# A change to a kernel

A Trainium2 kernel in raw Bass. Each change is traced through the code before it is run; then its result is given, and at the end why.

## The inputs

From the reference program:

~~~python
D_MODEL = 1024
BATCH = 1
SEQ = 512
DEPTH = 2
N_MEM = 256
N_EVEN = (DEPTH + 1) // 2
N_ODD = DEPTH // 2
ALPHA = (2.0 * DEPTH) ** 0.25
BETA = (8.0 * DEPTH) ** -0.25
LN_EPS = 1e-5
NEG = -1e30
POOL_WIDTH = D_MODEL // 2
POOL_WINDOWS = (2, 4, 8, 16)
POOL_GROUP = POOL_WIDTH // len(POOL_WINDOWS)
NSA_HEADS = 8
NSA_KV_HEADS = 2
NSA_HEAD_DIM = (D_MODEL // 2) // NSA_HEADS
NSA_GROUP = NSA_HEADS // NSA_KV_HEADS
CMP_BLOCK = 32
CMP_STRIDE = 16
SEL_BLOCK = 64
SEL_COUNT = 16
WINDOW = 512
Q_BLOCK = 128
N_BRANCH = 3
FORCE_SCORE = 1e4
ROPE_THETA = 500000.0
ROT_DIM = NSA_HEAD_DIM // 4
Q_WIDTH = NSA_HEADS * NSA_HEAD_DIM
KV_WIDTH = NSA_KV_HEADS * NSA_HEAD_DIM
GATE_WIDTH = NSA_HEADS * N_BRANCH
EVEN_SPLITS = (POOL_WIDTH, Q_WIDTH, GATE_WIDTH) + (KV_WIDTH,) * (2 * N_BRANCH)
EVEN_IN_WIDTH = sum(EVEN_SPLITS)
RNN_WIDTH = 1280
RNN_BLOCKS = 10
RNN_BLOCK_W = RNN_WIDTH // RNN_BLOCKS
CONV_WIDTH = 4
LRU_C = 8.0
X_HEADS = 4
X_HEAD_DIM = D_MODEL // X_HEADS
~~~

The reference program's inputs, by name, type and shape:

~~~text
x: float32 [1, 512, 1024]
mem: float32 [1, 256, 1024]
positions: int32 [1, 512]
e_w_in: float32 [1, 1024, 1816]
e_pool_w: float32 [1, 4, 128, 128]
e_pool_scale: float32 [1, 512]
e_cmp_pos_k: float32 [1, 32, 64]
e_cmp_pos_v: float32 [1, 32, 64]
e_cmp_wk: float32 [1, 2048, 64]
e_cmp_wv: float32 [1, 2048, 64]
e_w_out: float32 [1, 1024, 1024]
o_w_in: float32 [1, 1024, 2560]
o_conv_w: float32 [1, 4, 1280]
o_conv_b: float32 [1, 1280]
o_wa: float32 [1, 10, 128, 128]
o_ba: float32 [1, 1280]
o_wx: float32 [1, 10, 128, 128]
o_bx: float32 [1, 1280]
o_lambda: float32 [1, 1280]
o_w_out: float32 [1, 1280, 1024]
x_wq: float32 [2, 1024, 1024]
x_wkv: float32 [2, 1024, 2048]
x_wo: float32 [2, 1024, 1024]
f_w_up: float32 [2, 1024, 5632]
f_w_down: float32 [2, 2816, 1024]
ln_g: float32 [2, 3, 1024]
ln_b: float32 [2, 3, 1024]
~~~

## The kernel

This version passes the check below. Parts that the changes do not touch are left out, as marked.

~~~python
from contextlib import ExitStack
import numpy as np
import concourse.bass as bass
from concourse import mybir
F32 = mybir.dt.float32
F32R = mybir.dt.float32r
BF16 = mybir.dt.bfloat16
I32 = mybir.dt.int32
ALU = mybir.AluOpType
ACT = mybir.ActivationFunctionType
AX = mybir.AxisListType
P = 128
D = 1024
KT = D // P
SEQ = 512
TT = SEQ // P
MEM = 256
MT = MEM // P
# ... lines 19 to 23 left out
HEADS, KV_HEADS, HD = 8, 2, 64
GROUP = HEADS // KV_HEADS
GATES = HEADS * 3
CMP_BLOCK, CMP_STRIDE = 32, 16
NCMP = (SEQ - CMP_BLOCK) // CMP_STRIDE + 1
ROT = HD // 4
HALF = ROT // 2
RNN = 1280
RT = RNN // P
X_HEADS, X_HD = 4, D // 4
FFN = 2816
FT = FFN // P
PAD = 16
CONV = 4
COLS = 512
BANK = 512
# ... lines 40 to 49 left out
V_POSK, V_POSV = 0, CMP_BLOCK
# ... lines 51 to 61 left out
def shape_constants():
# ... lines 63 to 66 left out
    for g, w in enumerate(WINDOWS):
        c[:, C_PINV + g * PAD:C_PINV + (g + 1) * PAD] = 1.0 / np.minimum(np.arange(PAD) + 1, w)
    c[:, C_INVF:C_INVF + HALF] = np.float32(500000.0) ** (-np.arange(HALF, dtype=np.float32) * np.float32(2.0) / np.float32(ROT))
# ... lines 70 to 72 left out
        c[:, C_CMASK + t * 32:C_CMASK + (t + 1) * 32] = np.where(ends[None, :] <= tok[:, None], 0.0, NEG)
        c[:, C_ROWOK + t] = tok >= CMP_BLOCK - 1
    row = np.arange(P)
    c[:, C_SEL:C_SEL + KT] = row[:, None] % KT == np.arange(KT)
    c[:, C_LOW] = row // KT % 2
    c[:, C_LOW + 1] = 1 - 2 * c[:, C_LOW]
    return c
# ... lines 80 to 86 stand in the diff
    for l in range(DEPTH):
        if l:
            g += [("oin0", KT, 4, 0), ("oin1", KT, 4, 0), ("ra0", 0, 4, 0), ("ia0", 0, 4, 0)]
            g += [("oin2", KT, 4, 0), ("ra1", 0, 4, 0), ("ia1", 0, 4, 0)]
            g += [("oin3", KT, 4, 0), ("ra2", 0, 4, 0), ("oin4", KT, 4, 0)]
            g += [("oout0", RT, 0, 4), ("oout1", RT, 0, 4)]
        g += [(f"ln{l}0_0", 0, 4, 4), (f"ln{l}0_1", 0, 4, 4)]
        g += [(f"q{l}_0", KT, 4, 0), (f"q{l}_1", KT, 4, 0), (f"xattn{l}", 0, 0, 0)]
        g += [(f"xo{l}_0", 0, 4, 4), (f"xo{l}_1", 0, 4, 4)]
        g += [(f"wo{l}_0", KT, 0, 4), (f"wo{l}_1", KT, 0, 4)]
        if l == 0:
            g += [("k1_0", KT, 4, 0), ("k1_1", KT, 4, 0)]
        g += [(f"ln{l}1_0", 0, 4, 4), (f"ln{l}1_1", 0, 4, 4)]
        g += [(f"up{l}_{n}", KT, 2, 2) for n in range(FT // 2)]
        g += [(f"dn{l}_0", FT, 0, 4), (f"dn{l}_1", FT, 0, 4)]
        if l == 0:
            g += [("v1_0", KT, 2, 0), ("v1_1", KT, 2, 0)]
            g += [("ln02_0", 0, 4, 4), ("ln02_1", 0, 4, 4)]
    return g
PLAN = plan_groups()
INDEX = {name: i for i, (name, _, _, _) in enumerate(PLAN)}
CHUNK0 = {name: sum(k for _, k, _, _ in PLAN[:i]) for name, i in INDEX.items()}
ACT_BEFORE = {name: sum(a for _, _, a, _ in PLAN[:i]) for name, i in INDEX.items()}
# ... lines 110 to 116 left out
BRANCHES = ("sel", "win", "cmp")
UNIT_HEADS = [8, 4, 2, 2]
UNITS = [u for qb in range(TT) for u in
# ... lines 120 to 124 left out
def unit_blocks(u):
    qb, b, _, heads = UNITS[u]
    return [(kb, r) for kb in range(1 if b == "cmp" else qb + 1) for r in range(heads)]
PT_BEFORE = [sum((len(unit_blocks(v)) + 3) // 4 for v in range(u)) for u in range(len(UNITS) + 1)]
def hybrid_trunk(nc, a, out):
    ctx = ExitStack()
    with ctx:
        def at(name, shape, dt, offset):
            return nc.alloc_sbuf_tensor_at(name, shape, dt, offset=offset)
# ... lines 134 to 146 left out
        v_mem, o_v = place("v_mem", [P, MT, D], F32)
# ... lines 148 to 157 left out
        weight, _ = place("weight", [P, 2, HEADS], F32)
        gates, _ = place("gates", [P, TT, GATES], F32)
        kcT, _ = place("kcT", [P, KV_HEADS, NCMP], F32)
        vc_tok, _ = place("vc_tok", [NCMP, KV_HEADS * HD], F32)
        trig, _ = place("trig", [P, 2, TT + 1, HALF], F32)
        lru_c, _ = place("lru_c", [P, 2, RT], F32)
        bias_sel, _ = place("bias_sel", [2 * KT, KT], F32R)
        ln_g, o_ln = place("ln_g", [P, D], F32)
        ln_b, _ = place("ln_b", [P, D], F32)
        bias_raw, _ = place("bias_raw", [2 * KT, P], F32)
        bias_hi, _ = place("bias_hi", [2 * KT, P], F32R)
        bias_rows, _ = place("bias_rows", [2 * KT, P], F32R)
        cur[0] = o_ln + 10 * 2 * P * 4
        m0 = cur[0]
        mem_hi, _ = place("mem_hi", [P, KT, MEM], F32R)
        mem_lo, _ = place("mem_lo", [P, KT, MEM], F32R)
        G = cur[0]
# ... lines 175 to 199 stand in the diff
        rows_ps = at("rows_ps", [4, P], F32, G + 9216)
        rows_rg = at("rows_rg", [V_END - V_CONVW, P], F32, G + 9728)
        pos_i = at("pos_i", [P, TT + 1], I32, G + 16384)
        pos_f = at("pos_f", [P, TT + 1], F32, G + 16416)
        ang = at("ang", [P, 4, (TT + 1) * HALF], F32, G + 16448)
        q_x = at("q_x", [P, KT, SEQ], F32, G)
        px = at("px", [P, 2, X_HEADS, MEM], F32, G + 16384)
        pxT = at("pxT", [P, MT, X_HEADS, SEQ], F32, G + 24576)
        silu = at("silu", [P, 2, SEQ], F32, o_v)
        gf = at("gf", [P, 2, SEQ], F32, o_v + 4096)
# ... lines 210 to 226 left out
        ps = ctx.enter_context(nc.psum_tensor("ps", [P, 8, BANK], F32))
        def sem(name):
            return ctx.enter_context(nc.semaphore(name))
        w_landed = [sem(f"w_landed{i}") for i in range(RING)]
        s_x = [sem(f"s_x{t}") for t in range(TT)]
        s_consts, s_mem, s_rows, s_pos = sem("s_consts"), sem("s_mem"), sem("s_rows"), sem("s_pos")
        s_cmpw, s_poolw, s_lnp, s_wgates, s_posb = sem("s_cmpw"), sem("s_poolw"), sem("s_lnp"), sem("s_wgates"), sem("s_posb")
        s_out = sem("s_out")
        w_rounded, w_split, w_used = sem("w_rounded"), sem("w_split"), sem("w_used")
        filled = sem("filled")
        evac_a, evac_d = sem("evac_a"), sem("evac_d")
        a_chain, d_chain = sem("a_chain"), sem("d_chain")
# ... lines 239 to 244 stand in the diff
        x_scored, x_maxed, x_exped, x_scaled = sem("x_scored"), sem("x_maxed"), sem("x_exped"), sem("x_scaled")
        x_turned, xpt_d, xpt_a = sem("x_turned"), sem("xpt_d"), sem("xpt_a")
        ln_var, ln_sd, ln_coef, x_ready = sem("ln_var"), sem("ln_sd"), sem("ln_coef"), sem("x_ready")
        tile_turned, x_whole, x_whole_pool = sem("tile_turned"), sem("x_whole"), sem("x_whole_pool")
        bias_ready = sem("bias_ready")
        g_hi_ready, g_ready = sem("g_hi_ready"), sem("g_ready")
        conv_ready, ta_ready, m2_ready, mult_ready, h_ready = sem("conv_ready"), sem("ta_ready"), sem("m2_ready"), sem("mult_ready"), sem("h_ready")
        y_full, y_hi_ready, y_ready = sem("y_full"), sem("y_hi_ready"), sem("y_ready")
        sp_ready, sp_exp, lru_ready, pads_ready, keep_ready = sem("sp_ready"), sem("sp_exp"), sem("lru_ready"), sem("pads_ready"), sem("keep_ready")
# ... lines 254 to 300 left out
        def _(sp):
# ... lines 302 to 345 left out
            sp.wait_ge(filled, TURNED["ra2"])
# ... lines 347 to 362 left out
        def _(pool):
            for half in (0, 1):
                pool.dma_start(rows_posk[:, half, :], a["e_cmp_pos_k"][0]).then_inc(s_rows, 16)
                pool.dma_start(rows_posv[:, half, :], a["e_cmp_pos_v"][0]).then_inc(s_rows, 16)
# ... lines 367 to 371 left out
            for c in range(len(CHUNKS)):
                s, n = c % RING, WIDTH[c]
                pool.wait_ge(w_rounded, c + 1)
                nc.gpsimd.tensor_tensor(w_lo[:, s, :n], w_raw[:, s, :n], w_hi[:, s, :n].bitcast(F32),
                                        ALU.subtract).then_inc(w_split, 1)
# ... lines 377 to 380 left out
        def group_filled(eng, name):
            if PLAN[INDEX[name]][1]:
                eng.wait_ge(w_used, CHUNK0[name] + PLAN[INDEX[name]][1])
            else:
                eng.wait_ge(filled, TURNED[name])
        def probs_of(u, r):
            n = unit_width(u)
# ... lines 388 to 393 stand in the diff
        def quarter(p):
            return p.rearrange("p (k s) -> p k s", s=P)
        @block.tensor
        def _(pe):
            def begin(name):
                i = INDEX[name]
                if i >= 2:
                    before = PLAN[i - 2][0]
                    evacuated(before)
                return 4 * (i % 2)
            def evacuated(name):
                if ACT_AFTER[name]:
                    pe.wait_ge(evac_a, ACT_AFTER[name])
                if DVE_AFTER[name]:
                    pe.wait_ge(evac_d, DVE_AFTER[name])
            def passes(outp, k, steps, w, x, w_first):
                for n, (i, j) in enumerate(((0, 0), (0, 1), (1, 0))):
# ... lines 411 to 414 left out
            def turn(out_, in_, n=P):
                return nc.tensor.transpose(out_, in_, ident[0:n, 0:n])
            def turn_tokens(name, tok, tiles):
                b0 = begin(name)
# ... lines 419 to 421 left out
                last.then_inc(filled, 1)
            fm = (fm_hi, fm_lo)
            mem = (mem_hi, mem_lo)
            def product(name, act, tokens, feature_major, col0=(0, P, 2 * P, 3 * P), ready=None, order=None):
                b0, steps = begin(name), PLAN[INDEX[name]][1]
# ... lines 427 to 450 left out
            b0 = begin("small")
            pe.wait_ge(s_rows, 16 * 10)
            turn(ps[:, b0, V_POSK:V_POSK + CMP_BLOCK], rows_posk[:, :, :].rearrange("l a d -> l (a d)"), CMP_BLOCK)
            turn(ps[:, b0, V_POSV:V_POSV + CMP_BLOCK], rows_posv[:, :, :].rearrange("l a d -> l (a d)"), CMP_BLOCK)
            turn(ps[:, b0, V_PSCALE:V_PSCALE + 4], rows_ps[:, :], 4)
            turn(ps[:, b0, V_CONVW:V_END], rows_rg[:, :], V_END - V_CONVW).then_inc(filled, 1)
# ... lines 457 to 460 left out
            product("ein1", fm, SEQ, False)
            product("ein2", fm, SEQ, False)
            product("ein3", fm, SEQ, True, (0, GATES, GATES + P))
            product("k0_0", mem, MEM, True)
            b0 = begin("mix")
            pe.wait_ge(s_poolw, 16)
            pe.wait_ge(pooled_ready, 4)
# ... lines 468 to 479 stand in the diff
                for g in range(KV_HEADS):
                    for t in range(TT):
                        last = turn(ps[:, b0 + 2 * b + g, t * P:(t + 1) * P],
                                    kdup[:, b, t, g, :, :].rearrange("p a d -> p (a d)"))
            last.then_inc(filled, 1)
            b0 = begin("cmp")
            pe.wait_ge(rawpos_ready, 4)
            pe.wait_ge(s_cmpw, 64)
            for n in (0, 1):
                for g in range(KV_HEADS):
                    half = slice(g * HD, (g + 1) * HD)
                    for l in range(CMP_BLOCK):
                        src = raw_pos[half, n, l // CMP_STRIDE, l:l + (NCMP - 1) * CMP_STRIDE + 1:CMP_STRIDE]
                        nc.tensor.matmul(ps[0:NCMP, b0 + g, n * HD:(n + 1) * HD], src, cmp_w[half, n, l, :],
                                         start=(l == 0), stop=(l == CMP_BLOCK - 1))
            for t in range(TT):
                last = turn(ps[:, b0 + 2, t * GATES:(t + 1) * GATES], gateT[:, t * P:(t + 1) * P], GATES)
            last.then_inc(filled, 1)
            product("k0_1", mem, MEM, True)
            b0 = begin("tkc")
            pe.wait_ge(kcdup_ready, 1)
            for g in range(KV_HEADS):
                last = turn(ps[:, b0 + g, 0:NCMP], kc_dup[:, g, :, :].rearrange("p a d -> p (a d)"), NCMP)
            last.then_inc(filled, 1)
            evacuated("tkc")
            pe.wait_ge(tables_ready, 3)
            def scores(u):
                qb, b, h0, heads = UNITS[u]
                b0 = 2 * (u % 2)
                if b == "cmp":
                    for i in (0, 1):
                        nc.tensor.matmul(ps[:, b0 + i, 0:P].rearrange("p (r n) -> p r n", n=32)[:, :, 0:NCMP], ident_b[:, :],
# ... lines 512 to 527 stand in the diff
            def turn_probs(u):
                qb, b, h0, heads = UNITS[u]
                pe.wait_ge(exped, u + 1)
                blocks = unit_blocks(u)
                n = NCMP if b == "cmp" else P
                for j in range(0, len(blocks), 4):
                    i = PT_BEFORE[u] + j // 4
                    if i >= 2:
                        pe.wait_ge(pt_d, i - 1)
                    for jj, (kb, r) in enumerate(blocks[j:j + 4]):
                        p = probs_of(u, r)[:, kb * P:kb * P + n]
                        last = nc.tensor.matmul(ps[0:n, 4 + i % 2, jj * P:(jj + 1) * P], p, ident, start=True, stop=True,
                                                is_transpose=True if n == P else None)
                    last.then_inc(turned, 1)
            def weigh(u):
                qb, b, h0, heads = UNITS[u]
# ... lines 544 to 547 left out
                for r in range(heads):
                    g = (h0 + r) // GROUP
                    mine = [(i, kb) for i, (kb, rr) in enumerate(blocks) if rr == r]
                    for i, kb in mine:
                        if b == "cmp":
                            p, v = probsT[0:NCMP, u % 2, i, :], vc_tok[:, g * HD:(g + 1) * HD]
                        else:
                            c0 = 256 * BRANCHES.index(b) + P + g * HD
# ... lines 556 to 567 left out
            b0 = 4 * (INDEX["to"] % 2)
# ... lines 569 to 571 left out
            last.then_inc(filled, 1)
# ... lines 573 to 576 left out
            for l in range(DEPTH):
                if l:
                    def recurrence_gates(n):
# ... lines 580 to 582 left out
                        for i, kind in enumerate(("ra", "ia")):
                            b0 = begin(f"{kind}{n}") if (n, i) != (2, 1) else b0 + tiles
# ... lines 585 to 587 left out
                            if (n, i) != (2, 0):
                                last.then_inc(filled, 1)
# ... lines 590 to 600 left out
                def turn_normed(i):
                    v = 3 * l + i
                    pe.wait_ge(bias_ready, v + 1)
                    for t in range(TT):
                        if t % 2 == 0:
                            b0 = begin(f"ln{l}{i}_{t // 2}")
                        pe.wait_ge(x_ready, TT * v + t + 1)
                        for half in (0, 1):
                            dst = ps[:, b0 + 2 * (t % 2) + half, :]
                            for kk in range(4):
                                k = 4 * half + kk
                                nc.tensor.matmul(dst[:, kk * P:(kk + 1) * P], x_res[:, t, k * P:(k + 1) * P], ident,
                                                 start=(kk == 0), stop=False, is_transpose=True, skip_group_check=True)
                            last = nc.tensor.matmul(dst.rearrange("p (k s) -> p k s", s=P), bias_rows[:, :],
                                                    bias_sel[:, 4 * half:4 * half + 4].unsqueeze(2).to_broadcast([2 * KT, 4, P]),
                                                    start=False, stop=True, skip_group_check=True)
                        last.then_inc(tile_turned, 1)
                    evacuated(f"ln{l}{i}_1")
# ... lines 619 to 628 stand in the diff
                def x_scores_again(u):
                    pe.wait_ge(x_exped, l * TT + u - 1)
                    x_scores(u, range(X_HEADS)).then_inc(x_scored, 1)
                def x_turn(u):
                    pe.wait_ge(x_scaled, l * TT + u + 1)
                    if u >= 2:
# ... lines 635 to 641 stand in the diff
                    pe.wait_ge(xpt_a, l * TT + u + 1)
                def x_weigh(b0, j, r, t0, t1):
                    for m in range(MT):
                        c0 = r * X_HD + (j % 2) * P
                        last = nc.tensor.matmul(ps[:, b0 + j, t0 * P:t1 * P], v_mem[:, m, c0:c0 + P], pxT[:, m, r, t0 * P:t1 * P],
                                                start=(m == 0), stop=(m == MT - 1))
                    return last
                evacuated(f"q{l}_0")
                x_scores(0, (0, 1))
                x_scores(1, (0, 1))
                evacuated(f"q{l}_1")
                x_scores(0, (2, 3)).then_inc(x_scored, 1)
                x_scores(1, (2, 3)).then_inc(x_scored, 1)
                x_scores_again(2)
                x_turn(0)
                x_scores_again(3)
                x_turn(1)
# ... lines 659 to 674 stand in the diff
                if l == 0:
                    product("k1_0", mem, MEM, True)
                    product("k1_1", mem, MEM, True)
                turn_normed(1)
                for n in range(FT // 2):
                    product(f"up{l}_{n}", fm, SEQ, True)
                product(f"dn{l}_0", (g_hi, g_lo), SEQ, False, ready=lambda k: pe.wait_ge(g_ready, l * FT + k + 1))
                product(f"dn{l}_1", (g_hi, g_lo), SEQ, False)
                if l == 0:
                    product("v1_0", mem, MEM, False)
                    product("v1_1", mem, MEM, False)
                    turn_normed(2)
        @block.scalar
        def _(act):
# ... lines 689 to 694 left out
            def round_weights(last):
                for c in range(rounded[0], min(last, len(CHUNKS))):
# ... lines 697 to 700 left out
                    nc.scalar.activation(w_hi[:, s, :n], w_raw[:, s, :n], ACT.Copy).then_inc(w_rounded, 1)
# ... lines 702 to 705 left out
            def filled_by(name):
                round_weights(CHUNK0[name] + PLAN[INDEX[name]][1] + RING - 1)
                group_filled(act, name)
# ... lines 709 to 712 left out
            def copy_turned(name, hi, j):
                nc.scalar.activation(fm_target(hi, name, j), quarter(bank(name, j)), ACT.Copy).then_inc(evac_a, 1)
            def keys_evac(l, n):
                filled_by(f"k{l}_{n}")
                for j in range(4):
                    nc.scalar.activation(k_mem[:, 4 * n + j, :], bank(f"k{l}_{n}", j)[:, :MEM], ACT.Copy).then_inc(evac_a, 1)
            for name in ("x0", "x1"):
                group_filled(act, name)
                for j in range(4):
                    copy_turned(name, fm_hi, j)
            filled_by("small")
            nc.scalar.activation(chan[:, :], bank("small", 0)[:, 0:V_END], ACT.Copy).then_inc(evac_a, 1)
# ... lines 725 to 727 left out
            act.wait_ge(sp_ready, 1)
            nc.scalar.activation(lru_c[:, 1, :], lru_c[:, 0, :], ACT.Exp).then_inc(sp_exp, 1)
            act.wait_ge(pads_ready, 1)
            filled_by("ein0")
            for j in range(4):
                nc.scalar.activation(pool_in[:, j, PAD:], bank("ein0", j), ACT.Copy).then_inc(evac_a, 1)
# ... lines 734 to 743 stand in the diff
                nc.scalar.activation(raw_cmp[:, n, :], bank("ein3", 1 + n), ACT.Copy).then_inc(evac_a, 1)
            keys_evac(0, 0)
            filled_by("mix")
# ... lines 747 to 758 stand in the diff
            nc.scalar.activation(kc_tok[:, :, :], cmp_banks[:, :, 0:HD], ACT.Copy).then_inc(evac_a, 1)
            nc.scalar.activation(vc_tok[:, :].rearrange("n (g d) -> n g d", d=HD), cmp_banks[:, :, HD:2 * HD], ACT.Copy).then_inc(evac_a, 1)
            nc.scalar.activation(gates[:, :, :].rearrange("p t c -> p (t c)"), bank("cmp", 2)[:, 0:TT * GATES], ACT.Copy).then_inc(evac_a, 1)
            keys_evac(0, 1)
            filled_by("tkc")
            for g in range(KV_HEADS):
                nc.scalar.activation(kcT[:, g, :], bank("tkc", g)[:, 0:NCMP], ACT.Copy).then_inc(evac_a, 1)
            def exps(u):
                qb, b, h0, heads = UNITS[u]
                act.wait_ge(maxed, u + 1)
                for r in range(heads):
                    hh = h0 + r
                    n, c0 = NCMP if b == "cmp" else (qb + 1) * P, r // 2 * unit_width(u)
                    last = nc.scalar.activation(probs_of(u, r)[:, :n], ps[:, 2 * (u % 2) + hh % 2, c0:c0 + n], ACT.Exp,
# ... lines 773 to 779 left out
            for t in range(TT):
                nc.scalar.activation(fm_hi[:, 4:8, t * P:(t + 1) * P], quarter(bank("to", t)), ACT.Copy).then_inc(evac_a, 1)
            def values_evac(l):
                for n in (0, 1):
                    filled_by(f"v{l}_{n}")
                    for m in range(MT):
                        nc.scalar.activation(v_mem[:, m, 512 * n:512 * (n + 1)], bank(f"v{l}_{n}", m), ACT.Copy).then_inc(evac_a, 1)
            def norm(l, i, spread):
# ... lines 788 to 793 left out
                for t in range(TT):
# ... lines 795 to 799 left out
                    nc.scalar.activation(x_res[:, t, :], x_res[:, t, :], ACT.Copy, scale=lnc[:, 2, t:t + 1]).then_inc(x_ready, 1)
# ... lines 801 to 809 left out
            for l in range(DEPTH):
                if l:
                    def gelus(n):
                        first, tiles, name = GATE_SETS[n]
                        filled_by(name)
                        for j in range(tiles):
                            nc.scalar.activation(gelu[:, first + j, :], bank(name, j), ACT.Gelu_apprx_tanh).then_inc(evac_a, 1)
                    def y_rounded(n, meanwhile):
                        first, tiles, _ = GATE_SETS[n]
                        for j in range(tiles):
                            i = sum(s[1] for s in GATE_SETS[:n]) + j
                            act.wait_ge(y_full, i + 1)
                            nc.scalar.activation(y_hi[:, first + j, :], h[:, first + j, :], ACT.Copy).then_inc(y_hi_ready, 1)
# ... lines 823 to 826 left out
                    def x_evac(n):
# ... lines 828 to 832 left out
                        for j in range(tiles):
                            nc.scalar.activation(x_pad[:, n % 2, j, CONV - 1:], bank(name, b + j), ACT.Copy).then_inc(evac_a, 1)
                    def decays(n, meanwhile):
# ... lines 836 to 849 left out
                        act.wait_ge(evac_a, ACT_BEFORE[f"ra{n}"] + tiles)
# ... lines 851 to 857 left out
                        for j in range(tiles):
                            nc.scalar.activation(RA[n][:, j, :], RA[n][:, j, :], ACT.Exp,
                                                 scale=lru_c[:, 1, first + j:first + j + 1]).then_inc(ta_ready, 1)
# ... lines 861 to 885 left out
                for n in (0, 1):
                    filled_by(f"q{l}_{n}")
                    for j in range(4):
                        nc.scalar.activation(q_x[:, 4 * n + j, :], bank(f"q{l}_{n}", j), ACT.Copy, scale=X_HD ** -0.5).then_inc(evac_a, 1)
                def x_exps(u):
                    v = l * TT + u
                    act.wait_ge(x_maxed, v + 1)
                    if u >= 2:
# ... lines 894 to 905 stand in the diff
                x_exps(2)
                x_copy(1)
                x_exps(3)
                x_copy(2)
                x_copy(3)
                for n in (0, 1):
                    filled_by(f"xo{l}_{n}")
                    for j in range(4):
                        nc.scalar.activation(fm_hi[:, 4 * n + j, :], bank(f"xo{l}_{n}", j), ACT.Copy).then_inc(evac_a, 1)
# ... lines 915 to 919 left out
                for n in range(FT // 2):
                    name = f"up{l}_{n}"
                    filled_by(name)
                    for j in (0, 1):
                        if n:
                            act.wait_ge(evac_d, DVE_BEFORE[name] - 1 + j)
                        nc.scalar.activation(silu[:, j, :], bank(name, j), ACT.Silu).then_inc(evac_a, 1)
                    for j in (0, 1):
                        i = l * FT + 2 * n + j
                        act.wait_ge(evac_d, DVE_BEFORE[name] + j + 1)
                        nc.scalar.activation(g_hi[:, 2 * n + j, :], gf[:, j, :], ACT.Copy).then_inc(g_hi_ready, 1)
# ... lines 931 to 935 left out
        def _(dve):
# ... lines 937 to 941 left out
            def low_part(lo, full, hi, done):
                nc.vector.tensor_tensor(lo, full, hi.bitcast(F32), ALU.subtract).then_inc(done, 1)
            def turn_evac(name, hi, lo):
                for j in range(4):
                    dve.wait_ge(evac_a, ACT_BEFORE[name] + j + 1)
# ... lines 947 to 954 left out
            nc.vector.memset(pool_in[:, :, 0:PAD], 0.0).then_inc(pads_ready, 1)
# ... lines 956 to 1000 left out
            for g, win in enumerate(WINDOWS):
                dve.wait_ge(evac_a, ACT_BEFORE["ein0"] + g + 1)
# ... lines 1003 to 1008 left out
                settle(nc.vector.tensor_tensor(src[:, PAD:2 * PAD], src[:, PAD:2 * PAD],
                                               consts[:, C_PINV + g * PAD:C_PINV + (g + 1) * PAD], ALU.mult))
                settle(nc.vector.tensor_tensor(u[:, PAD:2 * PAD], src[:, PAD:2 * PAD], u[:, PAD:2 * PAD], ALU.subtract))
                nc.vector.scalar_tensor_tensor(out=u[:, 2 * PAD:], in0=src[:, 2 * PAD:], scalar=1.0 / win, in1=u[:, 2 * PAD:],
                                               op0=ALU.mult, op1=ALU.subtract).then_inc(pooled_ready, 1)
                dve.wait_ge(pooled_ready, g + 1)
            def rotate(x1, x2, cos, sin, tmp, done=None):
                t0, t1, t2 = tmp
                nc.vector.tensor_tensor(t0, x1, sin, ALU.mult)
                nc.vector.tensor_tensor(t1, x2, sin, ALU.mult)
                settle(nc.vector.tensor_tensor(t2, x1, cos, ALU.mult))
                settle(nc.vector.tensor_tensor(x2, x2, cos, ALU.mult))
                nc.vector.tensor_tensor(x1, t2, t1, ALU.subtract)
                last = nc.vector.tensor_tensor(x2, x2, t0, ALU.add)
                if done is None:
                    settle(last)
                else:
                    last.then_inc(done, 1)
# ... lines 1027 to 1036 stand in the diff
                    kh = kv_tok[:, t, 256 * b:256 * b + P].rearrange("p (g d) -> p g d", d=HD)
                    tmp = [rot_tmp[:, i, (b * TT + t) * 16:(b * TT + t + 1) * 16].rearrange("p (g d) -> p g d", d=HALF) for i in range(3)]
                    cs = [trig[:, i, t, :].unsqueeze(1).to_broadcast([P, KV_HEADS, HALF]) for i in (0, 1)]
                    rotate(kh[:, :, 0:HALF], kh[:, :, HALF:ROT], cs[0], cs[1], tmp)
                for t in range(TT):
                    src = kv_tok[:, t, 256 * b:256 * b + P].rearrange("p (g d) -> p g d", d=HD)
# ... lines 1043 to 1048 stand in the diff
                    c0 = (V_POSK, V_POSV)[n] + part * CMP_STRIDE
                    nc.vector.tensor_tensor(raw_pos[:, n, part, :].rearrange("p (b l) -> p b l", l=CMP_STRIDE),
                                            raw_cmp[:, n, :].rearrange("p (b l) -> p b l", l=CMP_STRIDE),
                                            chan[:, c0:c0 + CMP_STRIDE].unsqueeze(1).to_broadcast([P, SEQ // CMP_STRIDE, CMP_STRIDE]),
                                            ALU.add).then_inc(rawpos_ready, 1)
            for j in range(4):
# ... lines 1055 to 1063 stand in the diff
            nc.vector.tensor_copy(kc_dup[:, :, 1, :], kc).then_inc(kcdup_ready, 1)
            def row_max(u):
                qb, b, h0, heads = UNITS[u]
                dve.wait_ge(scored, u + 1)
                w, n = unit_width(u), NCMP if b == "cmp" else (qb + 1) * P
                s = ps[:, 2 * (u % 2):2 * (u % 2) + 2, 0:heads // 2 * w].rearrange("p i (r n) -> p i r n", n=w)[:, :, :, 0:n]
                m = negmax[:, u % 2, 0:heads].rearrange("p (r i) -> p i r", i=2)
                nc.vector.tensor_reduce(m, s, AX.X, ALU.max, negate=True).then_inc(maxed, 1)
            dve.wait_ge(evac_a, ACT_AFTER["cmp"])
# ... lines 1073 to 1075 left out
            for u, (qb, b, h0, heads) in enumerate(UNITS):
                n = NCMP if b == "cmp" else P
                blocks = unit_blocks(u)
                for j in range(0, len(blocks), 4):
                    i, m = PT_BEFORE[u] + j // 4, min(4, len(blocks) - j)
                    dve.wait_ge(turned, i + 1)
                    nc.vector.tensor_copy(probsT[0:n, u % 2, j:j + m, :].rearrange("p b q -> p (b q)"),
                                          ps[0:n, 4 + i % 2, 0:m * P]).then_inc(pt_d, 1)
# ... lines 1084 to 1096 left out
                if b == "cmp":
                    nc.vector.tensor_tensor(dst.rearrange("p (r d) -> p r d", d=HD), o, wb, ALU.mult).then_inc(o_evac, 1)
                    dve.wait_ge(o_evac, u + 1)
                else:
                    nc.vector.tensor_tensor(o_tmp[:, 0:heads * HD].rearrange("p (r d) -> p r d", d=HD), o, wb, ALU.mult).then_inc(o_evac, 1)
                    dve.wait_ge(o_evac, u + 1)
                    added += 1
                    nc.vector.tensor_tensor(dst, dst, o_tmp[:, 0:heads * HD], ALU.add).then_inc(o_ready, 1)
                    dve.wait_ge(o_ready, added)
            for t in range(TT):
                dve.wait_ge(evac_a, ACT_BEFORE["to"] + t + 1)
                low_part(fm_lo[:, 4:8, t * P:(t + 1) * P], quarter(bank("to", t)), fm_hi[:, 4:8, t * P:(t + 1) * P], evac_d)
            def add_residual(n, name, t):
# ... lines 1110 to 1112 left out
                nc.vector.scalar_tensor_tensor(out=xs, in0=xs, scalar=ALPHA, in1=bank(name, t), op0=ALU.mult,
                                               op1=ALU.add).then_inc(evac_d, 1)
            def half_stats(n, name, t):
                dve.wait_ge(evac_d, DVE_BEFORE[name] + t + 1)
# ... lines 1117 to 1156 left out
            for l in range(DEPTH):
                if l == 0:
                    norm(0, 0, ("eout0", "eout1"))
                if l:
# ... lines 1161 to 1164 left out
                    def conv(n):
                        first, tiles, name, b = RG_SETS[n]
                        for j in range(tiles):
                            dve.wait_ge(evac_a, ACT_BEFORE[name] + b + j + 1)
# ... lines 1169 to 1201 left out
                    def y_tile(n, j):
                        first, _, name = GATE_SETS[n]
                        dve.wait_ge(evac_a, ACT_BEFORE[name] + j + 1)
# ... lines 1205 to 1227 left out
                    recurrence(2)
                    for j in range(5):
                        if j < 4:
                            y_tile(2, j)
                        if j:
                            y_low(2, j - 1)
# ... lines 1234 to 1240 stand in the diff
                    wt = weight[:, u % 2, 0:X_HEADS]
                    settle(nc.vector.reciprocal(wt, rowsum[:, u % 2, 0:X_HEADS]))
                    nc.vector.tensor_tensor(px[:, u % 2, :, :], px[:, u % 2, :, :], wt.unsqueeze(2).to_broadcast([P, X_HEADS, MEM]),
# ... lines 1244 to 1250 stand in the diff
                x_scale(1)
                x_max(2)
                x_copy(0)
                x_scale(2)
                x_max(3)
                x_copy(1)
# ... lines 1257 to 1259 left out
                for n in (0, 1):
                    name = f"xo{l}_{n}"
                    for j in range(4):
                        dve.wait_ge(evac_a, ACT_BEFORE[name] + j + 1)
                        low_part(fm_lo[:, 4 * n + j, :], bank(name, j), fm_hi[:, 4 * n + j, :], evac_d)
                norm(l, 1, (f"wo{l}_0", f"wo{l}_1"))
                for n in range(FT // 2):
                    name = f"up{l}_{n}"
                    group_filled(dve, name)
                    for j in (0, 1):
                        i = l * FT + 2 * n + j
                        dve.wait_ge(evac_a, ACT_BEFORE[name] + j + 1)
# ... lines 1272 to 1274 left out
                        nc.vector.tensor_tensor(gf[:, j, :], silu[:, j, :], bank(name, 2 + j), ALU.mult).then_inc(evac_d, 1)
# ... lines 1276 to 1296 left out
~~~

## The check

Each version is built for the chip and then run in the instruction-level simulator with its race detector on. The run must end, and the outputs must be finite and agree with the reference within bounds. A version can fail by a data race, a semaphore race, a deadlock, NaN or inf, wrong values, a read of memory that it has not written, or a refusal by the build. The simulator fills memory that was never written with NaN and refuses most reads of bytes that still belong to an earlier tile.

## Change 1, to the kernel above

~~~diff
--- before.py
+++ after.py
@@ -80,7 +80,7 @@
 def plan_groups():
     g = [("x0", 0, 4, 4), ("x1", 0, 4, 4), ("small", 0, 1, 0)]
     g += [("ein0", KT, 4, 0), ("tm", 0, 4, 4), ("ein1", KT, 4, 0), ("ein2", KT, 4, 0), ("ein3", KT, 3, 0)]
-    g += [("k0_0", KT, 4, 0), ("mix", 0, 4, 4), ("tq", 0, 4, 0), ("tk", 0, 4, 0), ("cmp", 0, 3, 0), ("k0_1", KT, 4, 0), ("tkc", 0, 2, 0)]
+    g += [("k0_0", KT, 4, 0), ("mix", 0, 4, 4), ("tq0", 0, 2, 2), ("tq1", 0, 2, 2), ("tk", 0, 4, 4), ("cmp", 0, 3, 0), ("k0_1", KT, 4, 0), ("tkc", 0, 2, 0)]
     g += [("attn", 0, 0, 0), ("to", 0, 4, 4)]
     g += [("eout0", KT, 0, 4), ("eout1", KT, 0, 4)]
     g += [("v0_0", KT, 2, 0), ("v0_1", KT, 2, 0)]
@@ -175,25 +175,28 @@
         g_hi = at("g_hi", [P, FT, SEQ], F32R, G)
         g_lo = at("g_lo", [P, FT, SEQ], F32R, G + FT * SEQ * 4)
         assert G + 2 * FT * SEQ * 4 <= 229344, G + 2 * FT * SEQ * 4
-        q_tok = at("q_tok", [P, TT, 512], F32, G)
-        kv_tok = at("kv_tok", [P, TT, 512], F32, G + 8192)
-        qT = at("qT", [P, TT, SEQ], F32, G + 16384)
-        kT = at("kT", [P, 2, KV_HEADS, SEQ], F32, G + 24576)
-        kdup = at("kdup", [P, 2, TT, KV_HEADS, 2, HD], F32, G + 32768)
-        probs = at("probs", [P, 2, 2 * SEQ], F32, G + 40960)
-        raw_cmp = at("raw_cmp", [P, 2, SEQ], F32, G + 40960)
-        raw_pos = at("raw_pos", [P, 2, 2, SEQ], F32, G + 45056)
-        kc_tok = at("kc_tok", [NCMP, KV_HEADS, HD], F32, G)
-        kc_dup = at("kc_dup", [NCMP, KV_HEADS, 2, HD], F32, G + 512)
-        rot_tmp = at("rot_tmp", [P, 3, TT * HEADS * HALF], F32, G + 53248)
-        probsT = at("probsT", [P, 2, 2 * TT, P], F32, G + 57344)
-        o_tok = at("o_tok", [P, TT, 512], F32, G + 65536)
-        pool_in = at("pool_in", [P, 4, PAD + SEQ], F32, G + 57344)
-        pool_sum = at("pool_sum", [P, 2, PAD + SEQ], F32, G + 65792)
-        gateT = at("gateT", [GATES, SEQ], F32, G + 70016)
+        q_tok = at("q_tok", [P, TT, HEADS, 2, HD], F32, G)
+        q_tok_hi = at("q_tok_hi", [P, TT, HEADS, 2, HD], F32R, G)
+        o_tok = at("o_tok", [P, TT, 512], F32, G)
+        o_tmp = at("o_tmp", [P, HEADS * HD], F32, G + 8192)
+        kc_tok = at("kc_tok", [NCMP, KV_HEADS, HD], F32, G + 12288)
+        kc_dup = at("kc_dup", [NCMP, KV_HEADS, 2, HD], F32, G + 12800)
+        kc_tmp = at("kc_tmp", [NCMP, 3, KV_HEADS * HALF], F32, G + 13824)
+        kv_tok = at("kv_tok", [P, TT, 512], F32, G + 16384)
+        qT = at("qT", [P, HEADS, SEQ], F32R, G + 24576)
+        pool_w = at("pool_w", [P, 4, P], F32, G + 24576)
+        kT_hi = at("kT_hi", [P, 2, KV_HEADS, SEQ], F32R, G + 40960)
+        kT_lo = at("kT_lo", [P, 2, KV_HEADS, SEQ], F32R, G + 49152)
+        pool_in = at("pool_in", [P, 4, PAD + SEQ], F32, G + 40960)
+        pool_sum = at("pool_sum", [P, 2, PAD + SEQ], F32, G + 49408)
+        rot_tmp = at("rot_tmp", [P, 3, TT * HEADS * HALF], F32, G + 53632)
+        kdup = at("kdup", [P, 2, TT, KV_HEADS, 2, HD], F32, G + 57344)
+        probs = at("probs", [P, 2, 2 * SEQ], F32, G + 57344)
+        raw_pos = at("raw_pos", [P, 2, 2, SEQ], F32, G + 65536)
+        probsT = at("probsT", [P, 2, 2 * TT, P], F32, G + 65536)
         cmp_w = at("cmp_w", [P, 2, CMP_BLOCK, HD], F32, G + 73728)
-        o_tmp = at("o_tmp", [P, HEADS * HD], F32, G + 73728)
-        pool_w = at("pool_w", [P, 4, P], F32, G + 24576)
+        gateT = at("gateT", [GATES, SEQ], F32, o_v)
+        raw_cmp = at("raw_cmp", [P, 2, SEQ], F32, o_v + 2048)
         mem_tok = at("mem_tok", [P, MT, D], F32, G)
         rows_posk = at("rows_posk", [CMP_BLOCK, 2, HD], F32, G + 8192)
         rows_posv = at("rows_posv", [CMP_BLOCK, 2, HD], F32, G + 8704)
@@ -239,6 +242,7 @@
         tables_ready, cols_ready = sem("tables_ready"), sem("cols_ready")
         ang_ready, trig_ready = sem("ang_ready"), sem("trig_ready")
         pooled_ready, q_ready, kdup_ready, rawpos_ready = sem("pooled_ready"), sem("q_ready"), sem("kdup_ready"), sem("rawpos_ready")
+        q_rotated, q_hi_ready = sem("q_rotated"), sem("q_hi_ready")
         kcdup_ready = sem("kcdup_ready")
         scored, maxed, exped = sem("scored"), sem("maxed"), sem("exped")
         turned, pt_d, summed, pv_done, o_evac, o_ready = sem("turned"), sem("pt_d"), sem("summed"), sem("pv_done"), sem("o_evac"), sem("o_ready")
@@ -388,6 +392,8 @@
             return probs[:, u % 2, r * n:(r + 1) * n]
         def bank(name, j):
             return ps[:, 4 * (INDEX[name] % 2) + j, :]
+        def x_halves(l):
+            return 4 * (INDEX[f"q{l}_0"] % 2), 4 * (INDEX[f"q{l}_1"] % 2)
         def fm_target(tile_hi, name, j):
             t, k = 2 * int(name[-1] if name != "tm" else 0) + j // 2, 4 * (j % 2)
             return tile_hi[:, k:k + 4, t * P:(t + 1) * P]
@@ -468,12 +474,14 @@
             for g in range(4):
                 last = nc.tensor.matmul(ps[:, b0 + g, :], pool_w[:, g, :], pool_in[:, g, PAD:], start=True, stop=True)
             last.then_inc(filled, 1)
-            b0 = begin("tq")
             pe.wait_ge(q_ready, 1)
-            for j in range(4):
-                for t in range(TT):
-                    last = turn(ps[:, b0 + j, t * P:(t + 1) * P], q_tok[:, t, j * P:(j + 1) * P])
-            last.then_inc(filled, 1)
+            for n in (0, 1):
+                b0 = begin(f"tq{n}")
+                for j in range(4):
+                    for t in range(TT):
+                        hh = 4 * n + j
+                        last = turn(ps[:, b0 + j, t * P:(t + 1) * P], q_tok[:, t, hh, :, :].rearrange("p i d -> p (i d)"))
+                last.then_inc(filled, 1)
             b0 = begin("tk")
             pe.wait_ge(kdup_ready, 2)
             for b in (0, 1):
@@ -512,16 +520,17 @@
                                          cmask_b[:, qb, 0:NCMP].unsqueeze(1).to_broadcast([P, HEADS // 2, NCMP]),
                                          start=True, stop=False, skip_group_check=True)
                 for hh in range(h0, h0 + heads):
-                    half = slice((hh % 2) * HD, (hh % 2 + 1) * HD)
                     c0 = (hh - h0) // 2 * unit_width(u)
-                    q, g, bank_ = qT[half, hh // 2, qb * P:(qb + 1) * P], hh // GROUP, b0 + hh % 2
+                    q, g, bank_ = qT[:, hh, qb * P:(qb + 1) * P], hh // GROUP, b0 + hh % 2
                     if b == "cmp":
-                        last = nc.tensor.matmul(ps[:, bank_, c0:c0 + NCMP], q, kcT[half, g, :], start=False, stop=True,
+                        last = nc.tensor.matmul(ps[:, bank_, c0:c0 + NCMP], q.bitcast(F32), kcT[:, g, :], start=False, stop=True,
                                                 skip_group_check=True)
                     else:
                         n = (qb + 1) * P
-                        nc.tensor.matmul(ps[:, bank_, c0:c0 + n], q, kT[half, BRANCHES.index(b), g, :n], start=True, stop=False,
-                                         skip_group_check=True)
+                        m = max(n, 2 * P) if c0 + 2 * P <= BANK else n
+                        for i, k_ in enumerate((kT_hi, kT_lo)):
+                            nc.tensor.matmul(ps[:, bank_, c0:c0 + m], q, k_[:, BRANCHES.index(b), g, :m], start=(i == 0),
+                                             stop=False, skip_group_check=True)
                         last = nc.tensor.matmul(ps[:, bank_, c0 + qb * P:c0 + n], ident_b[:, :], causal_b[:, :], start=False,
                                                 stop=True, skip_group_check=True)
                 last.then_inc(scored, 1)
@@ -619,10 +628,11 @@
                 turn_normed(0)
                 product(f"q{l}_0", fm, SEQ, True)
                 product(f"q{l}_1", fm, SEQ, True)
+                sb, tb = x_halves(l)
                 def x_scores(u, heads):
                     for r in heads:
                         for k in (0, 1):
-                            last = nc.tensor.matmul(ps[:, 4 + 2 * (u % 2) + r // 2, (r % 2) * MEM:(r % 2 + 1) * MEM],
+                            last = nc.tensor.matmul(ps[:, sb + 2 * (u % 2) + r // 2, (r % 2) * MEM:(r % 2 + 1) * MEM],
                                                     q_x[:, 2 * r + k, u * P:(u + 1) * P], k_mem[:, 2 * r + k, :],
                                                     start=(k == 0), stop=(k == 1))
                     return last
@@ -635,7 +645,7 @@
                         copied(u - 2)
                     for m in range(MT):
                         for r in range(X_HEADS):
-                            last = turn(ps[:, 2 * (u % 2) + m, r * P:(r + 1) * P], px[:, u % 2, r, m * P:(m + 1) * P])
+                            last = turn(ps[:, tb + 2 * (u % 2) + m, r * P:(r + 1) * P], px[:, u % 2, r, m * P:(m + 1) * P])
                         last.then_inc(x_turned, 1)
                 def copied(u):
                     pe.wait_ge(xpt_d, l * TT + u + 1)
@@ -659,16 +669,16 @@
                 x_turn(2)
                 copied(TT - 2)
                 for j in (0, 1):
-                    x_weigh(0, j, 0, 0, TT - 1)
+                    x_weigh(tb, j, 0, 0, TT - 1)
                 x_turn(TT - 1)
                 copied(TT - 1)
                 for j in (0, 1):
-                    x_weigh(0, j, 0, TT - 1, TT)
+                    x_weigh(tb, j, 0, TT - 1, TT)
                 for j in (2, 3):
-                    last = x_weigh(0, j, 1, 0, TT)
+                    last = x_weigh(tb, j, 1, 0, TT)
                 last.then_inc(filled, 1)
                 for j in range(4):
-                    last = x_weigh(4, j, 2 + j // 2, 0, TT)
+                    last = x_weigh(sb, j, 2 + j // 2, 0, TT)
                 last.then_inc(filled, 1)
                 product(f"wo{l}_0", fm, SEQ, False, ready=lambda k: evacuated(f"xo{l}_{k // 4}") if k % 4 == 0 else None)
                 product(f"wo{l}_1", fm, SEQ, False)
@@ -734,10 +744,13 @@
             turn_evac("tm", mem_hi)
             filled_by("ein1")
             for j in range(4):
-                nc.scalar.activation(q_tok[:, j, :], bank("ein1", j), ACT.Copy, scale=HD ** -0.5).then_inc(evac_a, 1)
+                nc.scalar.activation(q_tok[:, j, :, 1, :], bank("ein1", j).rearrange("p (h d) -> p h d", d=HD), ACT.Copy, scale=HD ** -0.5).then_inc(evac_a, 1)
             filled_by("ein2")
             for j in range(4):
                 nc.scalar.activation(kv_tok[:, j, :], bank("ein2", j), ACT.Copy).then_inc(evac_a, 1)
+            for t in range(TT):
+                act.wait_ge(q_rotated, t + 1)
+                nc.scalar.activation(q_tok_hi[:, t, :, 0, :], q_tok[:, t, :, 1, :], ACT.Copy).then_inc(q_hi_ready, 1)
             filled_by("ein3")
             nc.scalar.activation(gateT[:, :], bank("ein3", 0)[0:GATES, :], ACT.Sigmoid).then_inc(evac_a, 1)
             for n in (0, 1):
@@ -747,12 +760,13 @@
             for j in range(4):
                 nc.scalar.activation(fm_hi[:, j, :], bank("mix", j), ACT.Copy,
                                      scale=chan[:, V_PSCALE + j:V_PSCALE + j + 1]).then_inc(evac_a, 1)
-            filled_by("tq")
-            for j in range(4):
-                nc.scalar.activation(qT[:, j, :], bank("tq", j), ACT.Copy).then_inc(evac_a, 1)
+            for n in (0, 1):
+                filled_by(f"tq{n}")
+                for j in (0, 1):
+                    nc.scalar.activation(qT[:, 4 * n + j, :], bank(f"tq{n}", j), ACT.Copy).then_inc(evac_a, 1)
             filled_by("tk")
             for j in range(4):
-                nc.scalar.activation(kT[:, j // 2, j % 2, :], bank("tk", j), ACT.Copy).then_inc(evac_a, 1)
+                nc.scalar.activation(kT_hi[:, j // 2, j % 2, :], bank("tk", j), ACT.Copy).then_inc(evac_a, 1)
             filled_by("cmp")
             b0 = 4 * (INDEX["cmp"] % 2)
             cmp_banks = ps[0:NCMP, b0:b0 + 2, :]
@@ -894,12 +908,12 @@
                         act.wait_ge(x_turned, MT * (v - 1))
                     for r in range(X_HEADS):
                         c0 = (r % 2) * MEM
-                        last = nc.scalar.activation(px[:, u % 2, r, :], ps[:, 4 + 2 * (u % 2) + r // 2, c0:c0 + MEM], ACT.Exp,
+                        last = nc.scalar.activation(px[:, u % 2, r, :], ps[:, x_halves(l)[0] + 2 * (u % 2) + r // 2, c0:c0 + MEM], ACT.Exp,
                                                     bias=negmax[:, u % 2, r:r + 1], accum_out=rowsum[:, u % 2, r:r + 1])
                     last.then_inc(x_exped, 1)
                 def x_copy(u):
                     act.wait_ge(x_turned, MT * (l * TT + u) + 2)
-                    nc.scalar.activation(pxT[:, 1, :, u * P:(u + 1) * P], quarter(ps[:, 2 * (u % 2) + 1, :]), ACT.Copy).then_inc(xpt_a, 1)
+                    nc.scalar.activation(pxT[:, 1, :, u * P:(u + 1) * P], quarter(ps[:, x_halves(l)[1] + 2 * (u % 2) + 1, :]), ACT.Copy).then_inc(xpt_a, 1)
                 x_exps(0)
                 x_exps(1)
                 x_copy(0)
@@ -1027,10 +1041,10 @@
             dve.wait_ge(trig_ready, 2)
             dve.wait_ge(evac_a, ACT_AFTER["ein1"])
             for t in range(TT):
-                qh = q_tok[:, t, :].rearrange("p (h d) -> p h d", d=HD)
+                qh = q_tok[:, t, :, 1, :]
                 tmp = [rot_tmp[:, i, t * 64:(t + 1) * 64].rearrange("p (h d) -> p h d", d=HALF) for i in range(3)]
                 cs = [trig[:, i, t, :].unsqueeze(1).to_broadcast([P, HEADS, HALF]) for i in (0, 1)]
-                rotate(qh[:, :, 0:HALF], qh[:, :, HALF:ROT], cs[0], cs[1], tmp, None if t < TT - 1 else q_ready)
+                rotate(qh[:, :, 0:HALF], qh[:, :, HALF:ROT], cs[0], cs[1], tmp, q_rotated)
             dve.wait_ge(evac_a, ACT_AFTER["ein2"])
             for b in (0, 1):
                 for t in range(TT):
@@ -1043,6 +1057,10 @@
                     last = nc.vector.tensor_copy(kdup[:, b, t, :, 0, :], src)
                     last = nc.vector.tensor_copy(kdup[:, b, t, :, 1, :], src)
                 last.then_inc(kdup_ready, 1)
+            for t in range(TT):
+                dve.wait_ge(q_hi_ready, t + 1)
+                last = nc.vector.tensor_tensor(q_tok[:, t, :, 1, :], q_tok[:, t, :, 1, :], q_tok[:, t, :, 0, :], ALU.subtract)
+            last.then_inc(q_ready, 1)
             for n in (0, 1):
                 dve.wait_ge(evac_a, ACT_BEFORE["ein3"] + 2 + n)
                 for part in (0, 1):
@@ -1055,9 +1073,16 @@
                 dve.wait_ge(evac_a, ACT_BEFORE["mix"] + j + 1)
                 nc.vector.scalar_tensor_tensor(out=fm_lo[:, j, :], in0=bank("mix", j), scalar=chan[:, V_PSCALE + j:V_PSCALE + j + 1],
                                                in1=fm_hi[:, j, :].bitcast(F32), op0=ALU.mult, op1=ALU.subtract).then_inc(evac_d, 1)
+            for n in (0, 1):
+                group_filled(dve, f"tq{n}")
+                for j in (2, 3):
+                    nc.vector.tensor_copy(qT[:, 4 * n + j, :], bank(f"tq{n}", j)).then_inc(evac_d, 1)
+            for j in range(4):
+                dve.wait_ge(evac_a, ACT_BEFORE["tk"] + j + 1)
+                low_part(kT_lo[:, j // 2, j % 2, :], bank("tk", j), kT_hi[:, j // 2, j % 2, :], evac_d)
             dve.wait_ge(evac_a, ACT_BEFORE["cmp"] + 1)
             kc = kc_tok[:, :, :]
-            tmp = [rot_tmp[0:NCMP, i, 128:144].rearrange("p (g d) -> p g d", d=HALF) for i in range(3)]
+            tmp = [kc_tmp[:, i, :].rearrange("p (g d) -> p g d", d=HALF) for i in range(3)]
             cs = [trig[0:NCMP, i, TT, :].unsqueeze(1).to_broadcast([NCMP, KV_HEADS, HALF]) for i in (0, 1)]
             rotate(kc[:, :, 0:HALF], kc[:, :, HALF:ROT], cs[0], cs[1], tmp)
             nc.vector.tensor_copy(kc_dup[:, :, 0, :], kc)
@@ -1234,7 +1259,8 @@
                     norm(1, 0, ("oout0", "oout1"))
                 def x_max(u):
                     dve.wait_ge(x_scored, l * TT + u + 1)
-                    s = ps[:, 4 + 2 * (u % 2):6 + 2 * (u % 2), :].rearrange("p b (h m) -> p (b h) m", m=MEM)
+                    b0 = x_halves(l)[0] + 2 * (u % 2)
+                    s = ps[:, b0:b0 + 2, :].rearrange("p b (h m) -> p (b h) m", m=MEM)
                     nc.vector.tensor_reduce(negmax[:, u % 2, 0:X_HEADS], s, AX.X, ALU.max, negate=True).then_inc(x_maxed, 1)
                 def x_scale(u):
                     dve.wait_ge(x_exped, l * TT + u + 1)
@@ -1244,7 +1270,7 @@
                                             ALU.mult).then_inc(x_scaled, 1)
                 def x_copy(u):
                     dve.wait_ge(x_turned, MT * (l * TT + u) + 1)
-                    nc.vector.tensor_copy(pxT[:, 0, :, u * P:(u + 1) * P], quarter(ps[:, 2 * (u % 2), :])).then_inc(xpt_d, 1)
+                    nc.vector.tensor_copy(pxT[:, 0, :, u * P:(u + 1) * P], quarter(ps[:, x_halves(l)[1] + 2 * (u % 2), :])).then_inc(xpt_d, 1)
                 x_max(0)
                 x_max(1)
                 x_scale(0)
~~~

### Trace

1. Hunks in order.
- plan_groups: `("tq", 0, 4, 0)` becomes `tq0`, `tq1` at (0, 2, 2); `tk` becomes (0, 4, 4). One more group, so later parities flip.
- Addresses: the tiles above G move, q_tok doubles, qT and kT_hi/kT_lo become F32R, kc_tmp is new, gateT and raw_cmp go to o_v.
- New semaphores `q_rotated`, `q_hi_ready`; helper `x_halves`.
- PE: q turned in two groups; scores contract over 128 rows, with two passes for sel/win; cross attention uses `sb`, `tb`.
- ACT: q goes to slot 1, rounded copy to slot 0; half the tq evacuation; kT_hi; `x_halves`.
- DVE: rotation increments `q_rotated`; the low part increments `q_ready`; other half of tq; kT_lo; kc_tmp; `x_halves`.

2. Indices. x0 0, x1 1, small 2, ein0 3, tm 4, ein1 5, ein2 6, ein3 7, k0_0 8, mix 9, tq0 10, tq1 11, tk 12, cmp 13, k0_1 14, tkc 15, attn 16, to 17, eout0 18, eout1 19, v0 20-21, ln 22-23, q0_0 24, q0_1 25, xattn 26, xo0_0 27, xo0_1 28. Evacuation order on ACT: mix 4, tq0 2, tq1 2, tk 4, cmp 3, k0_1 4, tkc 2. On DVE: mix 4, tq0 2, tq1 2, tk 4. Both match the plan entries. The definitions of ACT_AFTER, DVE_AFTER and TURNED are left out; `ACT_BEFORE` is printed as a running sum, and `dve.wait_ge(evac_a, ACT_AFTER["cmp"])` only makes sense as one too.

3. Can PE, ACT and DVE block one another over q? ACT evacuates ein1 and ein2, then waits `q_rotated` 1..4. DVE rotates q after `ACT_AFTER["ein1"]`, incrementing once per t, so the count reaches 4. DVE then needs `ACT_AFTER["ein2"]`, which ACT has issued before its first `q_rotated` wait. DVE turns k, then waits `q_hi_ready` 1..4, given by ACT. Neither leg needs a later PE group. PE meets `pe.wait_ge(q_ready, 1)` after mix, and only the last subtract increments it. No cycle appears in these lines.

4. Is the last rotation write visible to ACT? x1 is written just before x2, and only x2 increments. The Trainium skill's PSUM page describes the VectorE queue as strict FIFO, and an engine-attached increment fires on completion. The x1 write precedes it on that queue. `settle` is gone after each t, but the next t uses other rot_tmp columns (64t..64t+63). K rotations use columns 0..127, freed by t=0 and t=1, with settled instructions of t=2 and t=3 between. DVE's own subtract of slot 1 follows the ACT increment, which follows the rotation; the ordering is transitive.

5. Bytes above G. q_tok 0-16384; kv_tok 16384-24576; qT 24576-40960; kT_hi 40960-49152; kT_lo 49152-57344; pool_in 40960-49408; pool_sum 49408-53632; rot_tmp 53632-56704; kdup and probs 57344-65536; raw_pos and probsT 65536-73728; cmp_w from 73728. Overlaps, one at a time:
- mem_tok and the rows under q_tok: PE reads them in tm and small, before ein1 is filled.
- pos and ang (16384-17088) under kv_tok: DVE waits `trig_ready` 2 before rotating, but ACT writes kv_tok without that wait. The ang producers and readers are left out; ACT's tables come before this point, and DVE's angle work precedes `ang_ready`. The printed lines show no later reader.
- pool_w under qT: both writers wait for tq0 filled, after mix on PE.
- pool_in under kT_hi: written after tk is filled; mix waited `pooled_ready` 4.
- rot_tmp under kT_lo: written after DVE waits for ACT's tk copies, which follow `kdup_ready` and so the rotations, and the kc rotation now uses kc_tmp, so no later rot_tmp use remains.
- kc_tok, kc_dup, kc_tmp (12288-14016) inside q_tok: written after cmp is filled, past both q turns.
- o_tok and o_tmp inside q_tok: attention only.
- kdup under probs: exps come after tk is filled. raw_pos under probsT: written after `turned`, later than cmp on PE.

6. gateT at o_v (2048) and raw_cmp at o_v+2048 (4096) fit v_mem's 8192 bytes. v_mem is first written at v0, after eout1; PE has turned gateT in cmp and DVE has read raw_cmp by `rawpos_ready` 4. Other tiles at o_v in left-out lines cannot be judged.

7. Do the numbers come out? A turned q block is [tokens, 2·64], so rows 0-63 hold hi and rows 64-127 hold lo. kdup repeats k, so one 128-row product gives (hi+lo)·k. Passes over kT_hi and kT_lo sum to q·k. The cmp branch uses `q.bitcast(F32)` with kcT, doubled through kc_dup. Both operands of the wide passes are F32R, written as F32R by ACT and DVE.

8. The widened m. qb 0, width 128: c0=0 writes 0-255, c0=128 writes 128-383, c0=256 writes 256-511; at c0=384, 640 > 512 so m=128. Does spill corrupt a later head? Each next head in that bank opens with start=True, which the PSUM page says clears the bank's bits and overwrites the columns written. Earlier heads' finished columns lie below c0 and keep their data. qb 1: n=256, no spill. qb 3: n=512. The extra k columns 128-255 are written for all tokens. Sound.

9. Who orders kT_lo and DVE's half of qT before scores? `begin("tk")` waits tq0, `begin("cmp")` waits tq1, `begin("k0_1")` waits tk, evac_d included. All precede `scores(0)`.

10. Parity. tkc now uses banks 4 and 5 and k0_1 banks 0-3; `evacuated("tkc")` covers k0_1 before scores use 0-3. `to` moves to banks 4-7, where turned probabilities and the weighed sums were; its waits are left out. o_tok completeness needs `o_ready`, which DVE raises after its reads of those banks. eout0 in banks 0-3 follows the last `exped`, already awaited on PE.

11. Cross attention: q0_0 in 0-3 gives sb=0, tb=4; xo0_0=27 sits at 4 and xo0_1=28 at 0, matching `x_weigh(tb..)` and `x_weigh(sb..)`. Layer 1: q1_0=66, again 0. PE, ACT and DVE all use the helper. The recurrence code goes through begin and bank where printed.

12. Weighing: no printed fault. The riskiest new access is the F32R score read of kT_lo, closed by `begin("k0_1")` waiting on tk's evac_d. Residual risk lies in the left-out waits of `to` and in hidden tiles or names. The forecast is a pass.

Verdict before the run: it passes the check (chance of passing: 82 in 100).

### Result

The version read memory that it had not written, or went out of bounds.

~~~text
RuntimeError: Attempt to read data for sbuf tensor q_tok_83 (id: 40) accessed memory that's potentially conflicting with
  - q_tok_hi_84 (line 133, 
~~~

## Trying a fix

The message says that a read through `q_tok` (id 40) touched bytes that conflict with another tensor, `q_tok_hi`; it is cut after `line 133,`, which is the allocation call inside `at`, and it names no reading instruction. Change 1 places both tensors at G with one shape. ACT writes slot 0 only through `q_tok_hi`, but the DVE subtract and PE's `turn` read slot 0 through `q_tok`. Semaphores order these accesses; the fault is that the bytes belong to the other tensor. The repair here is to keep the F32R rounding of the write and give the bytes one owner. Writing through a bitcast view of `q_tok` does both and leaves the readers alone. The other new F32R tensors, `qT`, `kT_hi` and `kT_lo`, are written and read under their own names.

~~~diff
--- before.py
+++ after.py
@@ -177,5 +177,4 @@
         assert G + 2 * FT * SEQ * 4 <= 229344, G + 2 * FT * SEQ * 4
         q_tok = at("q_tok", [P, TT, HEADS, 2, HD], F32, G)
-        q_tok_hi = at("q_tok_hi", [P, TT, HEADS, 2, HD], F32R, G)
         o_tok = at("o_tok", [P, TT, 512], F32, G)
         o_tmp = at("o_tmp", [P, HEADS * HD], F32, G + 8192)
@@ -751,5 +750,5 @@
             for t in range(TT):
                 act.wait_ge(q_rotated, t + 1)
-                nc.scalar.activation(q_tok_hi[:, t, :, 0, :], q_tok[:, t, :, 1, :], ACT.Copy).then_inc(q_hi_ready, 1)
+                nc.scalar.activation(q_tok[:, t, :, 0, :].bitcast(F32R), q_tok[:, t, :, 1, :], ACT.Copy).then_inc(q_hi_ready, 1)
             filled_by("ein3")
             nc.scalar.activation(gateT[:, :], bank("ein3", 0)[0:GATES, :], ACT.Sigmoid).then_inc(evac_a, 1)
~~~

Both slots now belong to `q_tok`, so neither the subtract nor the turns cross into another tensor. The output view is still F32R, so the rounding and the low part stay as intended, and no address or semaphore count moves. The new risk is a bitcast on an output, where the printed bitcasts are on inputs. The run stopped early, so a later fault in attention or the shifted banks may still show. A pass is more likely than not. Chance of passing: 73 in 100.

The patched version passed the check.

The run confirms that one owner for slot 0 removes the refusal, that the bitcast output builds, and that attention and the shifted banks pass after it; the patched version was not run on a chip. Addresses, order and dtypes of the instructions stay as they were, so the patch quiets the check on a program that does the same. It adds no wait and gives up no part of the change. The hi/lo split stays whole.

## Why change 1 failed

The check's text gives the deciding rule: most reads of bytes that still belong to an earlier tile are refused. The message applies it to two tensors over the same bytes, and the order that `q_hi_ready` gives did not prevent the refusal. The message does not name the instruction; the DVE subtract is the likely one. Before the change `q_tok` was a plain F32 tensor, written and read under that one name.

On a chip the failing version would read the intended bytes, because `q_hi_ready` orders ACT's write before DVE's read and the address is the same (not run). Only the checker objects.

The trace in hindsight. Step 5 went wrong. It listed overlaps above G "one at a time" but never listed `q_tok_hi` against `q_tok`, a pair that overlaps completely and is live together. Step 4 followed DVE's subtract for slot 1 and did not ask under which name slot 0 had been written. Step 7 spoke of rows 0-63 holding hi without naming the tensor through which they are written. The trace treated correct order and correct bytes as enough.

Searching the code printed for the failing version for a write to `q_tok[..., 0, :]` finds none, which with the check's rule gives the failure before the run. Step 12's "no printed fault" was therefore false: it placed the residual risk in left-out lines although the fault is in printed ones. It named the read of `kT_lo` as the riskiest, although that tensor is written and read under one name. Steps 2, 8 and 9 hold on the group indices, the widened `m` and the waits before the scores, and the patched version passes without touching those lines.

To carry over. When a change declares two tensors over the same bytes, whether to get two dtypes or to reuse space, check for every read that the bytes were last written through that same tensor; a bitcast view of it counts as the same tensor. Correct semaphores do not satisfy a simulator that tracks ownership by tensor.
